# A change to a kernel

A Trainium2 kernel in Tile. Each change is traced through the code before it is run; then its result is given, and at the end why.

## The inputs

From the reference program:

~~~python
D_MODEL = 1024
BATCH = 1
SEQ = 256
DEPTH = 2
SSD_D_INNER = D_MODEL
SSD_HEADDIM = 64
SSD_HEADS = SSD_D_INNER // SSD_HEADDIM
SSD_GROUPS = 2
SSD_HPG = SSD_HEADS // SSD_GROUPS
SSD_STATE = 128
SSD_CONV = 4
SSD_CHUNK = 128
SSD_CONV_DIM = SSD_D_INNER + 2 * SSD_GROUPS * SSD_STATE
RET_HEADS = 4
RET_QK_DIM = 128
RET_HEAD_V = D_MODEL // RET_HEADS
RET_CHUNK = 128
ROPE_BASE = 10000.0
ATT_Q_HEADS = 16
ATT_KV_HEADS = 2
ATT_GROUP = ATT_Q_HEADS // ATT_KV_HEADS
ATT_HEAD_DIM = D_MODEL // ATT_Q_HEADS
WINDOW = 128
ATT_BLOCK = 128
REL_BUCKETS = 32
REL_MAX_EXACT = REL_BUCKETS // 2
REL_MAX_DIST = 128
N_BRANCH = 3
BRANCH_WIDTH = D_MODEL
D_FF = 2816
EPS = 1e-6
NEG = -1e30
IN_WIDTH = sum(IN_SPLIT_SIZES)
kernel_name = "hybrid_ssd_retention_swa_macaron"
~~~

The reference program's inputs, by name, type and shape:

~~~text
x: float32 [1, 256, 1024]
ffn1_pre_g: float32 [2, 1024]
ffn1_post_g: float32 [2, 1024]
w_ffn1_in: float32 [2, 1024, 5632]
w_ffn1_out: float32 [2, 2816, 1024]
mix_pre_g: float32 [2, 1024]
mix_post_g: float32 [2, 1024]
w_in: float32 [2, 1024, 10000]
conv_w: float32 [2, 4, 1536]
conv_b: float32 [2, 1536]
dt_bias: float32 [2, 16]
a_log: float32 [2, 16]
d_skip: float32 [2, 16]
ssd_norm_g: float32 [2, 1024]
ret_gn_g: float32 [2, 1024]
attn_sinks: float32 [2, 16]
rel_bias: float32 [32, 16]
b_gate: float32 [2, 3072]
w_branch: float32 [2, 3, 1024, 1024]
w_out: float32 [2, 1024, 1024]
ffn2_pre_g: float32 [2, 1024]
ffn2_post_g: float32 [2, 1024]
w_ffn2_in: float32 [2, 1024, 5632]
w_ffn2_out: float32 [2, 2816, 1024]
~~~

## The kernel

This version passes the check below. Parts that the changes do not touch are left out, as marked.

~~~python
import math
from contextlib import ExitStack
import numpy as np
import concourse.bass as bass
import concourse.tile as tile
from concourse import mybir
F32 = mybir.dt.float32
R = mybir.dt.float32r
AF = mybir.ActivationFunctionType
ALU = mybir.AluOpType
AX = mybir.AxisListType
P = 128
T = 256
NT = 2
D = 1024
DEPTH = 2
DFF = 2816
EPS = 1e-6
NEG = -1e30
KD = D // P
KF = DFF // P
NFC = DFF // 256
AK0, DT0, AQ0, RQ0, RK0 = 6672, 2560, 5648, 2576, 3088
RV0, RG0, XBC0, Z0, GATE0 = 3600, 4624, 1024, 0, 6928
WIN_COLS = [AQ0, AQ0 + 512, RQ0, RK0, RV0, RV0 + 512, XBC0, XBC0 + 512, XBC0 + 1024,
            RG0, RG0 + 512, GATE0 + 2 * D, GATE0 + 2 * D + 512, Z0, Z0 + 512,
            GATE0 + D, GATE0 + D + 512, GATE0, GATE0 + 512]
N4, N2, N1 = 17, 11, 6
class Trunk:
    def __init__(self, ctx, tc, A, last=None):
        self.tc, self.nc, self.A = tc, tc.nc, A
        pool = lambda name, bufs, **k: ctx.enter_context(tc.tile_pool(name=name, bufs=bufs, **k))
        self.const = pool("const", 1)
        self.big = pool("big", 1)
        self.rawp = pool("raw", 4)
        self.hlp = pool("hl", 8)
        self.gp = pool("gain", 3)
        self.sm = pool("small", 3)
        self.dram = pool("dram", 1, space=bass.MemoryType.DRAM)
        self.acc = pool("acc", 5, space=bass.MemoryType.PSUM)
        self.pst = pool("pst", 3, space=bass.MemoryType.PSUM)
        self.gens = []
    def t4(self, shape, dtype=F32, name="t4"):
        return self.big.tile([P] + shape, dtype, tag="t4", name=name, bufs=N4)
    def t2(self, shape, dtype=F32, name="t2"):
        return self.big.tile([P] + shape, dtype, tag="t2", name=name, bufs=N2)
    def t1(self, shape, dtype=F32, name="t1"):
        return self.big.tile([P] + shape, dtype, tag="t1", name=name, bufs=N1)
    def split(self, hi, lo, src):
        nc = self.nc
        nc.scalar.copy(out=hi, in_=src)
        nc.vector.tensor_tensor(out=lo, in0=src, in1=hi.bitcast(F32), op=ALU.subtract)
    def units(self, w_ap, u, width=512):
        nc = self.nc
        out = []
        for h in range(2):
            raw = self.rawp.tile([P, 2, width], F32, tag="raw", name="raw")
            nc.sync.dma_start(out=raw, in_=w_ap[2 * u + h].rearrange("p (k n) -> p k n", k=2))
            hl = self.hlp.tile([P, 2, 2, width], R, tag="hl", name="hl")
            self.split(hl[:, 0], hl[:, 1], raw)
            out += [(hl[:, 0, k], hl[:, 1, k]) for k in range(2)]
        return out
    def mm3(self, ps, xh, xl, wh, wl, start, stop):
        mm = self.nc.tensor.matmul
        mm(ps, xh, wl, start=start, stop=False)
        mm(ps, xh, wh, start=False, stop=False)
        mm(ps, xl, wh, start=False, stop=stop)
    def gemm(self, xT, t, slots, width=512):
        ps = self.acc.tile([P, 512], F32, tag="acc", name="acc")
        n = len(slots)
        ts = slice(t * P, t * P + P)
        for k, (wh, wl) in enumerate(slots):
            x = xT[k // 2]
            self.mm3(ps[:, :width], x[:, k % 2, 0, ts], x[:, k % 2, 1, ts], wh, wl, k == 0, k == n - 1)
        return ps
    def gain(self, name, l, off=0):
        g = self.gp.tile([P, D], F32, tag="gain", name="gain")
        self.nc.gpsimd.dma_start(out=g, in_=self.A[name][l, off:off + D].partition_broadcast(P))
        return g
    def small(self, n=1, name="s"):
        return self.sm.tile([P, n], F32, tag=f"sm{n}_{name}", name=name)
    def rstd(self, ss, eps):
        nc = self.nc
        v = self.small(1, "v")
        nc.vector.scalar_tensor_tensor(out=v, in0=ss[:, 0:1], scalar=eps, in1=ss[:, 1:2],
                                       op0=ALU.add, op1=ALU.add)
        r = self.small(1, "r")
        nc.gpsimd.tensor_tensor(out=r, in0=v, in1=self.mhalf, op=ALU.pow)
        return r
    def sumsq(self, parts, scale):
        ss = self.small(2, "ss")
        for i, p in enumerate(parts):
            j = self.t2([512], name="junk")
            self.nc.scalar.activation(out=j, in_=p, func=AF.Square, scale=scale, accum_out=ss[:, i:i + 1])
        return ss
    def transposed(self, dst, src, t):
        nc = self.nc
        ts = slice(t * P, t * P + P)
        n = src.shape[-1] // P
        for q in range(0, n, 4):
            m = min(4, n - q)
            ps = self.pst.tile([P, 4, P], F32, tag="pst", name="pT")
            for j in range(m):
                nc.tensor.transpose(ps[:, j], src[:, (q + j) * P:(q + j + 1) * P], self.ident)
            for j in range(0, m, 2):
                d = dst[(q + j) // 2]
                self.split(d[:, :, 0, ts], d[:, :, 1, ts], ps[:, j:j + 2])
    def new_T(self, n, name):
        return [self.t4([2, 2, T], R, name) for _ in range(n)]
    def prenorm(self, xT, t, g):
        nc = self.nc
        x = self.x
        r = self.rstd(self.sumsq([x[:, t, 0:512], x[:, t, 512:1024]], 1.0 / 32), EPS)
        xn = self.t4([D], name="xn")
        for i in range(2):
            s = slice(512 * i, 512 * i + 512)
            nc.vector.scalar_tensor_tensor(out=xn[:, s], in0=x[:, t, s], scalar=r, in1=g[:, s],
                                           op0=ALU.mult, op1=ALU.mult)
        self.transposed(xT, xn, t)
    def postnorm(self, t, ps, g, scale, eps):
        nc = self.nc
        x = self.x
        r = self.rstd(self.sumsq(ps, scale / 32), eps)
        tmp = self.t4([D], name="pn")
        for i in range(2):
            s = slice(512 * i, 512 * i + 512)
            nc.vector.scalar_tensor_tensor(out=tmp[:, s], in0=ps[i], scalar=r, in1=g[:, s],
                                           op0=ALU.mult, op1=ALU.mult)
            nc.vector.tensor_tensor(out=x[:, t, s], in0=x[:, t, s], in1=tmp[:, s], op=ALU.add)
    def pump(self, n=1):
        for _ in range(n):
            for g in list(self.gens):
                r = next(g, "done")
                if r == "done":
                    self.gens.remove(g)
                if r != "wait":
                    break
    def finish(self, g):
        for r in g:
            assert r != "wait"
        if g in self.gens:
            self.gens.remove(g)
    def copy(self, out, in_):
        self.flip = not getattr(self, "flip", False)
        if self.flip:
            self.nc.scalar.copy(out=out, in_=in_)
        else:
            self.nc.vector.tensor_copy(out=out, in_=in_)
    def pbank(self, dtype=F32):
        return self.pst.tile([P, 4, P], dtype, tag="pst", name="pb")
    def setup(self):
        nc, A = self.nc, self.A
        self.x = self.const.tile([P, NT, D], F32, name="x")
        for t in range(NT):
            nc.sync.dma_start(out=self.x[:, t], in_=A["x"][0, t * P:t * P + P])
        self.identr = self.const.tile([P, P], R, name="identr")
        ng = self.t1([P], name="ng")
        nc.gpsimd.dma_start(out=ng, in_=A["c_ident"])
        nc.vector.tensor_copy(out=self.identr, in_=ng)
        self.ident = self.identr.bitcast(F32)
        self.mhalf = self.const.tile([P, 1], F32, name="mhalf")
        nc.gpsimd.memset(self.mhalf, -0.5)
        ld = lambda n, shape: self.const_load(n, shape)
        self.triur = self.const.tile([P, P], R, name="triur")
        ng = self.t1([P], name="ng")
        nc.gpsimd.dma_start(out=ng, in_=A["c_triu"])
        nc.vector.tensor_copy(out=self.triur, in_=ng)
        self.triu = self.triur.bitcast(F32)
        self.ones = self.const.tile([P, 1], F32, name="ones")
        nc.gpsimd.memset(self.ones, 1.0)
        self.dmat = ld("c_dmat", [4, P])
        self.xi = ld("c_xi", [4, P])
        self.zeta = ld("c_zeta", [4])
        self.rope = ld("c_rope", [NT, 3, 64])
        self.revr = self.const.tile([P, P], R, name="revr")
        ng = self.t1([P], name="ng")
        nc.gpsimd.dma_start(out=ng, in_=A["c_rev"])
        nc.vector.tensor_copy(out=self.revr, in_=ng)
        self.negm = self.const.tile([P, P], R, name="negm")
        ng = self.t1([P], name="ng")
        nc.gpsimd.dma_start(out=ng, in_=A["c_negmask"])
        nc.vector.tensor_copy(out=self.negm, in_=ng)
        oh = self.t4([384], name="oh")
        nc.gpsimd.dma_start(out=oh[:32], in_=A["c_onehot"])
        rb = self.small(16, "rb")
        nc.gpsimd.dma_start(out=rb[:32], in_=A["rel_bias"])
        nr = self.t4([384], name="nr")
        nc.gpsimd.dma_start(out=nr[:16], in_=A["c_negrow"])
        ps = self.pst.tile([P, 512], F32, tag="pst", name="pb")
        nc.tensor.matmul(ps[:16, :384], rb[:32], oh[:32], start=True, stop=True)
        rows = self.t4([384], name="rows")
        nc.vector.tensor_tensor(out=rows[:16], in0=ps[:16, :384], in1=nr[:16], op=ALU.add)
        self.rows = self.dram.tile([16, 384], F32, name="rows")
        nc.gpsimd.dma_start(out=self.rows, in_=rows[:16])
    def const_load(self, n, shape):
        t = self.const.tile([P] + shape, F32, name=n)
        self.nc.gpsimd.dma_start(out=t, in_=self.A[n])
        return t
    def ffn(self, i, l):
        nc, A = self.nc, self.A
        gpre, gpost = self.gain(f"ffn{i}_pre_g", l), self.gain(f"ffn{i}_post_g", l)
        xT = self.new_T(4, "xT")
        for t in range(NT):
            self.prenorm(xT, t, gpre)
        hT = []
        for c in range(NFC):
            slots = self.units(A[f"w_ffn{i}_in"][l], 2 * c) + self.units(A[f"w_ffn{i}_in"][l], 2 * c + 1)
            d = self.new_T(1, "hT")
            hT += d
            for t in range(NT):
                ps = self.gemm(xT, t, slots)
                sl = self.t1([256], name="sl")
                nc.scalar.activation(out=sl, in_=ps[:, 0:256], func=AF.Silu)
                h = self.t1([256], name="h")
                nc.vector.tensor_tensor(out=h, in0=sl, in1=ps[:, 256:512], op=ALU.mult)
                self.transposed(d, h, t)
        slots = []
        for u in range(11):
            slots += self.units(A[f"w_ffn{i}_out"][l], u)
        y = {}
        for n in range(2):
            for t in range(NT):
                y[t, n] = self.gemm(hT, t, slots[n * KF:n * KF + KF])
                if n:
                    self.postnorm(t, [y[t, 0], y[t, 1]], gpost, 2.0, 4 * EPS)
    def bias_tile(self, h0):
        b = self.t4([4, 256], name="bias")
        src = bass.AP(self.rows.tensor, self.rows.offset + 384 * h0, [[1, P], [384, 4], [1, 256]])
        self.nc.gpsimd.dma_start(out=b, in_=src)
        return b
    def att_kv(self, t, ps):
        nc, S = self.nc, self.S
# ... lines 233 to 242 left out
        nc.scalar.copy(out=vn, in_=ps[:, P:2 * P])
        pT = self.pbank()
# ... lines 245 to 251 left out
        self.copy(S["av"][:, 1 - t], pv[:, 0])
    def att_q(self, g, t, ps):
        nc, S = self.nc, self.S
        ps = ps.rearrange("p (h d) -> p h d", h=8)
        qn = self.t4([8, 2, 64], R, "qn")
        nc.scalar.activation(out=qn[:, :, 0], in_=ps, func=AF.Copy, scale=0.125)
        nc.vector.scalar_tensor_tensor(out=qn[:, :, 1], in0=ps, scalar=0.125, in1=qn[:, :, 0].bitcast(F32),
                                       op0=ALU.mult, op1=ALU.subtract)
        q = self.t4([8, P], R, "qT")
        for h in range(0, 8, 4):
            pT = self.pbank(R)
            for j in range(4):
                nc.tensor.transpose(pT[:, j], qn[:, h + j].rearrange("p o d -> p (o d)"), self.identr)
            self.copy(q[:, h:h + 4], pT.bitcast(F32))
        S[f"aq{g}{t}"] = q
    def att(self):
        nc, S = self.nc, self.S
        while "aq00" not in S:
            yield "wait"
        kT, vt = S["kT"], S["av"]
        o = [self.t4([16, 64], name="oatt") for t in range(NT)]
        for g in range(2):
            while f"aq{g}1" not in S:
                yield "wait"
            qT = [S.pop(f"aq{g}{t}") for t in range(NT)]
            for hb in range(0, 8, 4):
                h0 = 8 * g + hb
                bias = self.bias_tile(h0)
                for t in range(NT):
                    w = P + t * P
                    ks = slice(T - w, T)
                    vo = 1 - t
                    s = self.t4([4, 256], name="s")[:, :, :w]
                    mx = self.small(4, "mx")
                    for j in range(0, 4, 2):
                        pS = self.pst.tile([P, 2, 256], F32, tag="pst", name="pS")
                        for i in range(2):
                            for hl in range(2):
                                nc.tensor.matmul(pS[:, i, :w], qT[t][:, hb + j + i], kT[:, g, hl, ks],
                                                 start=hl == 0, stop=hl == 1)
                        for i in range(2):
                            nc.vector.tensor_tensor_reduce(
                                out=s[:, j + i], in0=pS[:, i, :w], in1=bias[:, j + i, :w], scale=1.0,
                                scalar=self.sink[:, h0 + j + i:h0 + j + i + 1], op0=ALU.add, op1=ALU.max,
                                accum_out=mx[:, j + i:j + i + 1])
                        yield
                    nm = self.small(4, "nm")
                    nc.vector.tensor_scalar(out=nm, in0=mx, scalar1=-1.0, scalar2=None, op0=ALU.mult)
                    dn = self.small(4, "dn")
                    nc.vector.tensor_tensor(out=dn, in0=self.sink[:, h0:h0 + 4], in1=nm, op=ALU.add)
                    nc.scalar.activation(out=dn, in_=dn, func=AF.Exp)
                    l = self.small(4, "l")
                    for j in range(4):
                        nc.scalar.activation(out=s[:, j], in_=s[:, j], func=AF.Exp, bias=nm[:, j:j + 1],
                                             accum_out=l[:, j:j + 1])
                    nc.vector.tensor_tensor(out=l, in0=l, in1=dn, op=ALU.add)
                    rl = self.small(4, "rl")
                    nc.vector.reciprocal(out=rl, in_=l)
                    yield
                    pT = []
                    for b in range(t + 1):
                        pp = self.pbank()
                        for j in range(4):
                            nc.tensor.transpose(pp[:, j], s[:, j, b * P:b * P + P], self.ident)
                        pt = self.t2([4, P], name="pT")
                        self.copy(pt, pp)
                        pT.append(pt)
                    yield
                    po = self.pst.tile([P, 4, 64], F32, tag="pst", name="po")
                    for j in range(4):
                        for b in range(t + 1):
                            nc.tensor.matmul(po[:, j], pT[b][:, j], vt[:, vo + b, 64 * g:64 * g + 64],
                                             start=b == 0, stop=b == t)
                    nc.vector.tensor_tensor(out=o[t][:, h0:h0 + 4], in0=po,
                                            in1=rl.unsqueeze(2).to_broadcast([P, 4, 64]), op=ALU.mult)
                    yield
        for t in range(NT):
            S[f"y2{t}"] = o[t].rearrange("p h d -> p (h d)")
    def rotate(self, key, t, ps):
        nc, S = self.nc, self.S
        ps = ps.rearrange("p (h o d) -> p h o d", h=4, o=2)
        a = self.t2([4, 2, 64], name="ra")
        b = self.t2([4, 2, 64], name="rb")
        cs = self.rope[:, t]
        nc.vector.tensor_tensor(out=a, in0=ps, in1=cs[:, 0].unsqueeze(1).unsqueeze(1).to_broadcast([P, 4, 2, 64]),
                                op=ALU.mult)
        for o in range(2):
            nc.vector.tensor_tensor(out=b[:, :, o], in0=ps[:, :, 1 - o],
                                    in1=cs[:, 1 + o].unsqueeze(1).to_broadcast([P, 4, 64]), op=ALU.mult)
        nc.vector.tensor_tensor(out=a, in0=a, in1=b, op=ALU.add)
        a = a.rearrange("p h o d -> p h (o d)")
        pT = self.pbank()
        for h in range(4):
            nc.tensor.transpose(pT[:, h], a[:, h], self.ident)
        q = S[f"{key}{t}"] = self.t2([4, P], name=key)
        self.copy(q, pT)
        if key == "rq" and t == 1:
            S["qx"] = self.t2([4, P], name="qx")
            nc.vector.tensor_tensor(out=S["qx"], in0=q, in1=self.xi, op=ALU.mult)
        if key == "rk" and t == 0:
            S["kz"] = self.t2([4, P], name="kz")
            nc.vector.tensor_tensor(out=S["kz"], in0=a, in1=self.zeta.unsqueeze(2).to_broadcast([P, 4, P]),
                                    op=ALU.mult)
    def ret(self):
        nc, S = self.nc, self.S
        while "rk1" not in S:
            yield "wait"
        pm = []
        for t in range(NT):
# ... lines 361 to 368 left out
        while "rv11" not in S:
            yield "wait"
        v = [S["rv0"], S["rv1"]]
        kz, qx = S["kz"], S["qx"]
        kv = self.t4([4, 256], name="kv")
        for h in range(0, 4, 2):
            pk = self.pst.tile([P, 2, 256], F32, tag="pst", name="pk")
# ... lines 376 to 380 left out
        for t in range(NT):
            y = self.t4([D], name="yret")
            for n in range(2):
                while f"rg{n}{t}" not in S:
                    yield "wait"
                g = S.pop(f"rg{n}{t}")
                po = self.pst.tile([P, 2, 256], F32, tag="pst", name="po")
# ... lines 388 to 412 left out
            S[f"y1{t}"] = y
    def silu2(self, ps, dtype=F32, name="gz"):
        nc = self.nc
        g = self.t2([512], name=name)
        nc.scalar.activation(out=g, in_=ps, func=AF.Tanh, scale=0.5)
        nc.vector.scalar_tensor_tensor(out=g, in0=g, scalar=1.0, in1=ps, op0=ALU.add, op1=ALU.mult)
        return g
    def ssd_dt(self):
        nc, S = self.nc, self.S
        x = S["dt"]
        sm = lambda n: self.sm.tile([P, NT, 16], F32, tag="dt_" + n, bufs=1, name=n)
# ... lines 424 to 428 left out
        nc.vector.reciprocal(out=d, in_=d)
# ... lines 430 to 441 left out
        dah = self.sm.tile([P, 2, NT, 16], R, tag="dah", bufs=1, name="dah")
        self.split(dah[:, 0], dah[:, 1], da)
        pc = self.pst.tile([P, 512], F32, tag="pst", name="pc")
# ... lines 445 to 454 left out
    def conv(self, i, ps):
        nc, S = self.nc, self.S
        for j in range(2):
            b = 2 * i + j
            if b % 4 == 0:
                c4 = self.t4([4, T], name="xc")
                S.setdefault("blk", []).extend(c4[:, n] for n in range(4))
            p = ps[:, j]
            w = self.cw[:, b]
            a = self.t1([T], name="ca")
            nc.scalar.activation(out=a, in_=p, func=AF.Identity, bias=w[:, 4:5], scale=w[:, 3:4])
            for d in (1, 2, 3):
                nc.vector.scalar_tensor_tensor(out=a[:, d:], in0=p[:, :T - d], scalar=w[:, 3 - d:4 - d],
                                               in1=a[:, d:], op0=ALU.mult, op1=ALU.add)
            th = self.t1([T], name="th")
            nc.scalar.activation(out=th, in_=a, func=AF.Tanh)
            nc.vector.scalar_tensor_tensor(out=S["blk"][b], in0=th, scalar=1.0, in1=a, op0=ALU.add, op1=ALU.mult)
        S[f"xbc{i}"] = True
    def ssd(self):
        nc, S = self.nc, self.S
        while "dt" not in S:
            yield "wait"
        dt, dah, nacs, eo, dx = self.ssd_dt()
        yield
        while "xbc5" not in S:
            yield "wait"
        blk = S["blk"]
        xdt = [self.t4([16, 64], name="xdt") for t in range(NT)]
        xsd = [self.t4([16, 64], name="xsd") for t in range(NT)]
        for t in range(NT):
            for q in range(2):
                pp = self.pst.tile([P, 8, 64], F32, tag="pst", name="px")
# ... lines 487 to 495 left out
        B, C = blk[8:10], blk[10:12]
        bn = self.t1([2, P], name="bn")
        pp = self.pbank()
# ... lines 499 to 502 left out
        pp = self.pbank()
# ... lines 504 to 512 left out
        for g in range(2):
            ps = self.pst.tile([P, 512], F32, tag="pst", name="pp")
# ... lines 515 to 518 left out
        for t in range(NT):
            y = xsd[t].rearrange("p h d -> p (h d)")
            for g in range(2):
                L = self.t4([8, P], name="L")
# ... lines 523 to 536 left out
                py = self.pst.tile([P, 8, 64], F32, tag="pst", name="py")
# ... lines 538 to 541 left out
                if t:
                    po = self.pst.tile([P, 8, 64], F32, tag="pst", name="po")
# ... lines 544 to 550 left out
                while f"z{g}{t}" not in S:
                    yield "wait"
                ys = y[:, 512 * g:512 * g + 512]
                nc.vector.tensor_tensor(out=ys, in0=ys, in1=S.pop(f"z{g}{t}"), op=ALU.mult)
# ... lines 555 to 562 left out
    def mixer_consts(self, l):
        nc, A = self.nc, self.A
        c = lambda n, w: self.sm.tile([P] + w, F32, tag="mc_" + n, bufs=1, name=n)
        bc = lambda ap: ap.partition_broadcast(P)
        self.sink, self.ea, self.dsk, self.dtb = (c(n, [16]) for n in ("sink", "ea", "dsk", "dtb"))
        for t, n in ((self.sink, "attn_sinks"), (self.ea, "a_log"), (self.dsk, "d_skip"), (self.dtb, "dt_bias")):
            nc.gpsimd.dma_start(out=t, in_=bc(A[n][l]))
        nc.scalar.activation(out=self.ea, in_=self.ea, func=AF.Exp)
        self.cw = c("cw", [12, 5])
        nc.gpsimd.dma_start(out=self.cw, in_=A["w_conv"][l])
        nc.vector.tensor_scalar(out=self.cw, in0=self.cw, scalar1=0.5, scalar2=None, op0=ALU.mult)
    def mix(self, l):
        nc, A = self.nc, self.A
        self.mixer_consts(l)
        gpre, gret = self.gain("mix_pre_g", l), self.gain("ret_gn_g", l)
        self.gssd = self.gain("ssd_norm_g", l)
        S = self.S = {}
        xT = self.new_T(4, "xT")
        for t in range(NT):
            self.prenorm(xT, t, gpre)
        att, ret, ssd = self.att(), self.ret(), self.ssd()
        self.gens = [att, ret, ssd]
        W = lambda i: self.units(A["w_main"][l], 2 * i) + self.units(A["w_main"][l], 2 * i + 1)
        dtt = self.sm.tile([P, NT, 16], F32, tag="dt_x", bufs=1, name="dtx")
        slots = self.units(A["w_kvdt"][l], 0, 272) + self.units(A["w_kvdt"][l], 1, 272)
        for t in range(NT):
            ps = self.gemm(xT, t, slots, 272)
            nc.vector.tensor_tensor(out=dtt[:, t], in0=ps[:, 256:272], in1=self.dtb, op=ALU.add)
            self.att_kv(t, ps)
        S["dt"] = dtt
        self.pump(2)
        ci = 0
        for key in ("aq0", "aq1", "rq", "rk", "rv0", "rv1"):
            slots = W(ci)
            ci += 1
            for t in range(NT):
                ps = self.gemm(xT, t, slots)
                if key[:2] == "aq":
                    self.att_q(int(key[2]), t, ps)
                elif key[:2] == "rv":
                    n = int(key[2])
                    if n == 0:
                        S[f"rv{t}"] = self.t4([D], name="rv")
                    self.copy(S[f"rv{t}"][:, 512 * n:512 * n + 512], ps)
                    S[f"rv{n}{t}"] = True
                else:
                    self.rotate(key, t, ps)
                self.pump(NPUMP)
        for c in range(3):
            slots = W(ci)
            ci += 1
            for b in range(2):
                ps = self.acc.tile([P, 2, T], F32, tag="acc", name="xbc")
                for j in range(2):
                    cs = slice((2 * b + j) * P, (2 * b + j) * P + P)
                    for k, (wh, wl) in enumerate(slots):
                        x = xT[k // 2]
                        self.nc.tensor.matmul(ps[:, j], wl[:, cs], x[:, k % 2, 0], start=k == 0, stop=False)
                        self.nc.tensor.matmul(ps[:, j], wh[:, cs], x[:, k % 2, 0], start=False, stop=False)
                        self.nc.tensor.matmul(ps[:, j], wh[:, cs], x[:, k % 2, 1], start=False, stop=k == KD - 1)
                self.conv(2 * c + b, ps)
                self.pump(NPUMP)
        for n in range(2):
            slots = W(ci)
            ci += 1
            for t in range(NT):
                g = self.silu2(self.gemm(xT, t, slots))
                nc.vector.tensor_tensor(out=g, in0=g, in1=gret[:, 512 * n:512 * n + 512], op=ALU.mult)
                S[f"rg{n}{t}"] = g
                self.pump(NPUMP)
        acc = [self.t4([D], name="ysum") for t in range(NT)]
        for m, gen in ((2, att), (1, ret), (0, ssd)):
            if m == 1:
                for n in range(2):
                    slots = W(ci)
                    ci += 1
                    for t in range(NT):
                        S[f"z{n}{t}"] = self.silu2(self.gemm(xT, t, slots))
                        self.pump(NPUMP)
            bg = self.gain("b_gate", l, m * D)
            gate = {}
            for n in range(2):
                slots = W(ci)
                ci += 1
                for t in range(NT):
                    ps = self.gemm(xT, t, slots)
                    g = self.t2([512], name="gate")
                    nc.vector.tensor_tensor(out=g, in0=ps, in1=bg[:, 512 * n:512 * n + 512], op=ALU.add)
                    nc.scalar.activation(out=g, in_=g, func=AF.Tanh, scale=0.5)
                    gate[t, n] = g
                    self.pump(NPUMP)
            self.finish(gen)
            yT = self.new_T(4, "yT")
            for t in range(NT):
                self.transposed(yT, S[f"y{m}{t}"], t)
            slots = []
            for u in range(4):
                slots += self.units(A["w_branch"][l], 4 * m + u)
            for t in range(NT):
                for n in range(2):
                    ps = self.gemm(yT, t, slots[8 * n:8 * n + 8])
                    a = acc[t][:, 512 * n:512 * n + 512]
                    if m == 2:
                        nc.vector.scalar_tensor_tensor(out=a, in0=gate[t, n], scalar=1.0, in1=ps,
                                                       op0=ALU.add, op1=ALU.mult)
                    else:
                        g = gate[t, n]
                        nc.vector.scalar_tensor_tensor(out=g, in0=g, scalar=1.0, in1=ps,
                                                       op0=ALU.add, op1=ALU.mult)
                        nc.vector.tensor_tensor(out=a, in0=a, in1=g, op=ALU.add)
                    self.pump(NPUMP)
                if m == 0:
                    if t == 0:
                        ysT = self.new_T(4, "ysT")
                    self.transposed(ysT, acc[t], t)
        gpost = self.gain("mix_post_g", l)
        slots = []
        for u in range(4):
            slots += self.units(A["w_out"][l], u)
        for t in range(NT):
            y = [self.gemm(ysT, t, slots[8 * n:8 * n + 8]) for n in range(2)]
            self.postnorm(t, y, gpost, 1.0, 4 * EPS)
NPUMP = 2
def trunk(ctx, tc, A, stop=99):
    k = Trunk(ctx, tc, A)
    k.setup()
    n = 0
    for l in range(DEPTH):
        for f in (lambda: k.ffn(1, l), lambda: k.mix(l), lambda: k.ffn(2, l)):
            if n < stop:
                f()
            n += 1
    for t in range(NT):
        tc.nc.sync.dma_start(out=A["out"][0, t * P:t * P + P], in_=k.x[:, t])
def host(inputs):
    f = {n: np.asarray(v) for n, v in inputs.items()}
    out = {}
    def pack(w, width):
        return np.ascontiguousarray(w.reshape(DEPTH, -1, 2, P, width).transpose(0, 1, 3, 2, 4)).reshape(
            DEPTH, -1, P, 2 * width)
    for i in (1, 2):
# ... lines 704 to 752 left out
def kernel(**inputs):
    import concourse.bacc as bacc
    from concourse.bass_utils import run_bass_kernel_spmd
    arrays = host(inputs)
    nc = bacc.Bacc("TRN2", target_bir_lowering=False, num_devices=1)
    A = {n: nc.dram_tensor(n, a.shape, mybir.dt.from_np(a.dtype), kind="ExternalInput").ap()
         for n, a in arrays.items()}
    A["out"] = nc.dram_tensor("out", (1, T, D), F32, kind="ExternalOutput").ap()
    with tile.TileContext(nc) as tc:
        with ExitStack() as ctx:
            trunk(ctx, tc, A)
    return run_bass_kernel_spmd(nc, [arrays], core_ids=[0]).results[0]["out"]
~~~

## The check

Each version is built for the chip and then run in the instruction-level simulator with its race detector on. The run must end, and the outputs must be finite and agree with the reference within bounds. A version can fail by a data race, a semaphore race, a deadlock, NaN or inf, wrong values, a read of memory that it has not written, or a refusal by the build. The simulator fills memory that was never written with NaN and refuses most reads of bytes that still belong to an earlier tile. Tile gives a tile its slot at its first write; tiles of one tag take their slots in the order in which the code first writes them, while other ready work may be reordered; a deadlock over slots is found when the kernel is built. The race detector takes semaphore waits and drains, with what follows from them, as order. Queue order serves between TensorE's matmuls and transposes, except in the row-tile case below; on another engine it does not order a compute instruction's write after an earlier compute instruction's read, whatever the distance. It also counts as data races, when nothing orders them, two engines on one PSUM bank and 32-partition quadrant, reads included; two matmuls from different row tiles of one tiling mode into one bank and quadrant; and two Pool instructions in which different Q7 cores both read or both write the same 16 partitions, the cores being counted from each operand's start partition. A wait on an engine's compute instruction covers its earlier compute instructions. Most reads of SBUF or PSUM bytes last written under another tensor's name are refused, padding included.

## Change 1, to the kernel above

~~~diff
--- before.py
+++ after.py
@@ -25,7 +25,7 @@
 WIN_COLS = [AQ0, AQ0 + 512, RQ0, RK0, RV0, RV0 + 512, XBC0, XBC0 + 512, XBC0 + 1024,
             RG0, RG0 + 512, GATE0 + 2 * D, GATE0 + 2 * D + 512, Z0, Z0 + 512,
             GATE0 + D, GATE0 + D + 512, GATE0, GATE0 + 512]
-N4, N2, N1 = 17, 11, 6
+N4, N2, N1 = 17, 10, 6
 class Trunk:
     def __init__(self, ctx, tc, A, last=None):
         self.tc, self.nc, self.A = tc, tc.nc, A
@@ -90,7 +90,7 @@
     def sumsq(self, parts, scale):
         ss = self.small(2, "ss")
         for i, p in enumerate(parts):
-            j = self.t2([512], name="junk")
+            j = self.big.tile([P, 512], mybir.dt.bfloat16, tag="junk", bufs=1, name="junk")
             self.nc.scalar.activation(out=j, in_=p, func=AF.Square, scale=scale, accum_out=ss[:, i:i + 1])
         return ss
     def transposed(self, dst, src, t):
@@ -117,24 +117,25 @@
             nc.vector.scalar_tensor_tensor(out=xn[:, s], in0=x[:, t, s], scalar=r, in1=g[:, s],
                                            op0=ALU.mult, op1=ALU.mult)
         self.transposed(xT, xn, t)
-    def postnorm(self, t, ps, g, scale, eps):
+    def postnorm(self, t, ps, g, scale, eps, out=False):
         nc = self.nc
         x = self.x
+        yg = []
+        for i in range(2):
+            y = self.t2([512], name="yg")
+            nc.vector.tensor_tensor(out=y, in0=ps[i], in1=g[:, 512 * i:512 * i + 512], op=ALU.mult)
+            yg.append(y)
         r = self.rstd(self.sumsq(ps, scale / 32), eps)
-        tmp = self.t4([D], name="pn")
         for i in range(2):
             s = slice(512 * i, 512 * i + 512)
-            nc.vector.scalar_tensor_tensor(out=tmp[:, s], in0=ps[i], scalar=r, in1=g[:, s],
-                                           op0=ALU.mult, op1=ALU.mult)
-            nc.vector.tensor_tensor(out=x[:, t, s], in0=x[:, t, s], in1=tmp[:, s], op=ALU.add)
-    def pump(self, n=1):
-        for _ in range(n):
-            for g in list(self.gens):
-                r = next(g, "done")
-                if r == "done":
-                    self.gens.remove(g)
-                if r != "wait":
-                    break
+            nc.vector.scalar_tensor_tensor(out=x[:, t, s], in0=yg[i], scalar=r, in1=x[:, t, s],
+                                           op0=ALU.mult, op1=ALU.add)
+            if out:
+                nc.sync.dma_start(out=self.A["out"][0, t * P:t * P + P, s], in_=x[:, t, s])
+    def pump(self):
+        for g in list(self.gens):
+            if next(g, "done") == "done":
+                self.gens.remove(g)
     def finish(self, g):
         for r in g:
             assert r != "wait"
@@ -150,16 +151,22 @@
         return self.pst.tile([P, 4, P], dtype, tag="pst", name="pb")
     def setup(self):
         nc, A = self.nc, self.A
+        self.ready = False
         self.x = self.const.tile([P, NT, D], F32, name="x")
         for t in range(NT):
-            nc.sync.dma_start(out=self.x[:, t], in_=A["x"][0, t * P:t * P + P])
+            for i in range(2):
+                s = slice(512 * i, 512 * i + 512)
+                nc.sync.dma_start(out=self.x[:, t, s], in_=A["x"][0, t * P:t * P + P, s])
+        self.mhalf = self.const.tile([P, 1], F32, name="mhalf")
+        nc.gpsimd.memset(self.mhalf, -0.5)
         self.identr = self.const.tile([P, P], R, name="identr")
         ng = self.t1([P], name="ng")
         nc.gpsimd.dma_start(out=ng, in_=A["c_ident"])
         nc.vector.tensor_copy(out=self.identr, in_=ng)
         self.ident = self.identr.bitcast(F32)
-        self.mhalf = self.const.tile([P, 1], F32, name="mhalf")
-        nc.gpsimd.memset(self.mhalf, -0.5)
+    def tables(self):
+        nc, A = self.nc, self.A
+        self.ready = True
         ld = lambda n, shape: self.const_load(n, shape)
         self.triur = self.const.tile([P, P], R, name="triur")
         ng = self.t1([P], name="ng")
@@ -196,33 +203,43 @@
         t = self.const.tile([P] + shape, F32, name=n)
         self.nc.gpsimd.dma_start(out=t, in_=self.A[n])
         return t
-    def ffn(self, i, l):
+    def begin(self, gname, l):
+        g = self.gain(gname, l)
+        xT = self.new_T(4, "xT")
+        return xT, lambda t: self.prenorm(xT, t, g)
+    def ffn_out_slots(self, i, l):
+        return sum((self.units(self.A[f"w_ffn{i}_out"][l], u) for u in range(11)), [])
+    def close(self, order, gemm, gpost, scale, nxt):
+        y = {}
+        for n, t in order:
+            y[t, n] = gemm(n, t)
+            if n:
+                self.postnorm(t, [y[t, 0], y[t, 1]], gpost, scale, 4 * EPS, nxt is None)
+                if nxt:
+                    nxt(t)
+    def ffn(self, i, l, xT, nxt):
         nc, A = self.nc, self.A
-        gpre, gpost = self.gain(f"ffn{i}_pre_g", l), self.gain(f"ffn{i}_post_g", l)
-        xT = self.new_T(4, "xT")
-        for t in range(NT):
-            self.prenorm(xT, t, gpre)
-        hT = []
-        for c in range(NFC):
-            slots = self.units(A[f"w_ffn{i}_in"][l], 2 * c) + self.units(A[f"w_ffn{i}_in"][l], 2 * c + 1)
-            d = self.new_T(1, "hT")
-            hT += d
-            for t in range(NT):
-                ps = self.gemm(xT, t, slots)
-                sl = self.t1([256], name="sl")
-                nc.scalar.activation(out=sl, in_=ps[:, 0:256], func=AF.Silu)
-                h = self.t1([256], name="h")
-                nc.vector.tensor_tensor(out=h, in0=sl, in1=ps[:, 256:512], op=ALU.mult)
-                self.transposed(d, h, t)
-        slots = []
-        for u in range(11):
-            slots += self.units(A[f"w_ffn{i}_out"][l], u)
-        y = {}
-        for n in range(2):
-            for t in range(NT):
-                y[t, n] = self.gemm(hT, t, slots[n * KF:n * KF + KF])
-                if n:
-                    self.postnorm(t, [y[t, 0], y[t, 1]], gpost, 2.0, 4 * EPS)
+        gpost = self.gain(f"ffn{i}_post_g", l)
+        w = A[f"w_ffn{i}_in"][l]
+        hT, slots = [], {}
+        order = [(0, 0), (1, 0), (0, 1), (1, 1)] + [(c, t) for c in range(2, NFC) for t in range(NT)]
+        for c, t in order:
+            if c not in slots:
+                slots[c] = self.units(w, 2 * c) + self.units(w, 2 * c + 1)
+                hT += self.new_T(1, "hT")
+            ps = self.gemm(xT, t, slots[c])
+            sl = self.t1([256], name="sl")
+            nc.scalar.activation(out=sl, in_=ps[:, 0:256], func=AF.Silu)
+            h = self.t1([256], name="h")
+            nc.vector.tensor_tensor(out=h, in0=sl, in1=ps[:, 256:512], op=ALU.mult)
+            self.transposed(hT[c:c + 1], h, t)
+            if (c, t) == (2, 1) and not self.ready:
+                self.tables()
+        slots = self.ffn_out_slots(i, l)
+        nxT, nx = nxt() if nxt else (None, None)
+        self.close([(0, 0), (0, 1), (1, 0), (1, 1)],
+                   lambda n, t: self.gemm(hT, t, slots[n * KF:n * KF + KF]), gpost, 2.0, nx)
+        return nxT
     def bias_tile(self, h0):
         b = self.t4([4, 256], name="bias")
         src = bass.AP(self.rows.tensor, self.rows.offset + 384 * h0, [[1, P], [384, 4], [1, 256]])
@@ -264,67 +281,66 @@
                 nc.tensor.transpose(pT[:, j], qn[:, h + j].rearrange("p o d -> p (o d)"), self.identr)
             self.copy(q[:, h:h + 4], pT.bitcast(F32))
         S[f"aq{g}{t}"] = q
-    def att(self):
+    def att(self, g):
         nc, S = self.nc, self.S
-        while "aq00" not in S:
+        while f"aq{g}1" not in S:
             yield "wait"
         kT, vt = S["kT"], S["av"]
-        o = [self.t4([16, 64], name="oatt") for t in range(NT)]
-        for g in range(2):
-            while f"aq{g}1" not in S:
-                yield "wait"
-            qT = [S.pop(f"aq{g}{t}") for t in range(NT)]
-            for hb in range(0, 8, 4):
-                h0 = 8 * g + hb
-                bias = self.bias_tile(h0)
-                for t in range(NT):
-                    w = P + t * P
-                    ks = slice(T - w, T)
-                    vo = 1 - t
-                    s = self.t4([4, 256], name="s")[:, :, :w]
-                    mx = self.small(4, "mx")
-                    for j in range(0, 4, 2):
-                        pS = self.pst.tile([P, 2, 256], F32, tag="pst", name="pS")
-                        for i in range(2):
-                            for hl in range(2):
-                                nc.tensor.matmul(pS[:, i, :w], qT[t][:, hb + j + i], kT[:, g, hl, ks],
-                                                 start=hl == 0, stop=hl == 1)
-                        for i in range(2):
-                            nc.vector.tensor_tensor_reduce(
-                                out=s[:, j + i], in0=pS[:, i, :w], in1=bias[:, j + i, :w], scale=1.0,
-                                scalar=self.sink[:, h0 + j + i:h0 + j + i + 1], op0=ALU.add, op1=ALU.max,
-                                accum_out=mx[:, j + i:j + i + 1])
-                        yield
-                    nm = self.small(4, "nm")
-                    nc.vector.tensor_scalar(out=nm, in0=mx, scalar1=-1.0, scalar2=None, op0=ALU.mult)
-                    dn = self.small(4, "dn")
-                    nc.vector.tensor_tensor(out=dn, in0=self.sink[:, h0:h0 + 4], in1=nm, op=ALU.add)
-                    nc.scalar.activation(out=dn, in_=dn, func=AF.Exp)
-                    l = self.small(4, "l")
+        if g == 0:
+            S["o"] = [self.t4([16, 64], name="oatt") for t in range(NT)]
+        o = S["o"]
+        qT = [S.pop(f"aq{g}{t}") for t in range(NT)]
+        for hb in range(0, 8, 4):
+            h0 = 8 * g + hb
+            bias = self.bias_tile(h0)
+            for t in range(NT):
+                w = P + t * P
+                ks = slice(T - w, T)
+                vo = 1 - t
+                s = self.t4([4, 256], name="s")[:, :, :w]
+                mx = self.small(4, "mx")
+                for j in range(0, 4, 2):
+                    pS = self.pst.tile([P, 2, 256], F32, tag="pst", name="pS")
+                    for i in range(2):
+                        for hl in range(2):
+                            nc.tensor.matmul(pS[:, i, :w], qT[t][:, hb + j + i], kT[:, g, hl, ks],
+                                             start=hl == 0, stop=hl == 1)
+                    for i in range(2):
+                        nc.vector.tensor_tensor_reduce(
+                            out=s[:, j + i], in0=pS[:, i, :w], in1=bias[:, j + i, :w], scale=1.0,
+                            scalar=self.sink[:, h0 + j + i:h0 + j + i + 1], op0=ALU.add, op1=ALU.max,
+                            accum_out=mx[:, j + i:j + i + 1])
+                yield
+                nm = self.small(4, "nm")
+                nc.vector.tensor_scalar(out=nm, in0=mx, scalar1=-1.0, scalar2=None, op0=ALU.mult)
+                dn = self.small(4, "dn")
+                nc.vector.tensor_tensor(out=dn, in0=self.sink[:, h0:h0 + 4], in1=nm, op=ALU.add)
+                nc.scalar.activation(out=dn, in_=dn, func=AF.Exp)
+                l = self.small(4, "l")
+                for j in range(4):
+                    nc.scalar.activation(out=s[:, j], in_=s[:, j], func=AF.Exp, bias=nm[:, j:j + 1],
+                                         accum_out=l[:, j:j + 1])
+                nc.vector.tensor_tensor(out=l, in0=l, in1=dn, op=ALU.add)
+                rl = self.small(4, "rl")
+                nc.vector.reciprocal(out=rl, in_=l)
+                yield
+                pT = []
+                for b in range(t + 1):
+                    pp = self.pbank()
                     for j in range(4):
-                        nc.scalar.activation(out=s[:, j], in_=s[:, j], func=AF.Exp, bias=nm[:, j:j + 1],
-                                             accum_out=l[:, j:j + 1])
-                    nc.vector.tensor_tensor(out=l, in0=l, in1=dn, op=ALU.add)
-                    rl = self.small(4, "rl")
-                    nc.vector.reciprocal(out=rl, in_=l)
-                    yield
-                    pT = []
+                        nc.tensor.transpose(pp[:, j], s[:, j, b * P:b * P + P], self.ident)
+                    pt = self.t2([4, P], name="pT")
+                    self.copy(pt, pp)
+                    pT.append(pt)
+                yield
+                po = self.pst.tile([P, 4, 64], F32, tag="pst", name="po")
+                for j in range(4):
                     for b in range(t + 1):
-                        pp = self.pbank()
-                        for j in range(4):
-                            nc.tensor.transpose(pp[:, j], s[:, j, b * P:b * P + P], self.ident)
-                        pt = self.t2([4, P], name="pT")
-                        self.copy(pt, pp)
-                        pT.append(pt)
-                    yield
-                    po = self.pst.tile([P, 4, 64], F32, tag="pst", name="po")
-                    for j in range(4):
-                        for b in range(t + 1):
-                            nc.tensor.matmul(po[:, j], pT[b][:, j], vt[:, vo + b, 64 * g:64 * g + 64],
-                                             start=b == 0, stop=b == t)
-                    nc.vector.tensor_tensor(out=o[t][:, h0:h0 + 4], in0=po,
-                                            in1=rl.unsqueeze(2).to_broadcast([P, 4, 64]), op=ALU.mult)
-                    yield
+                        nc.tensor.matmul(po[:, j], pT[b][:, j], vt[:, vo + b, 64 * g:64 * g + 64],
+                                         start=b == 0, stop=b == t)
+                nc.vector.tensor_tensor(out=o[t][:, h0:h0 + 4], in0=po,
+                                        in1=rl.unsqueeze(2).to_broadcast([P, 4, 64]), op=ALU.mult)
+                yield
         for t in range(NT):
             S[f"y2{t}"] = o[t].rearrange("p h d -> p (h d)")
     def rotate(self, key, t, ps):
@@ -571,43 +587,52 @@
         self.cw = c("cw", [12, 5])
         nc.gpsimd.dma_start(out=self.cw, in_=A["w_conv"][l])
         nc.vector.tensor_scalar(out=self.cw, in0=self.cw, scalar1=0.5, scalar2=None, op0=ALU.mult)
-    def mix(self, l):
+    def mix(self, l, xT, nxt):
         nc, A = self.nc, self.A
         self.mixer_consts(l)
-        gpre, gret = self.gain("mix_pre_g", l), self.gain("ret_gn_g", l)
+        gret = self.gain("ret_gn_g", l)
         self.gssd = self.gain("ssd_norm_g", l)
         S = self.S = {}
-        xT = self.new_T(4, "xT")
-        for t in range(NT):
-            self.prenorm(xT, t, gpre)
-        att, ret, ssd = self.att(), self.ret(), self.ssd()
-        self.gens = [att, ret, ssd]
+        att, ret, ssd = [self.att(g) for g in range(2)], [self.ret()], [self.ssd()]
+        self.gens = att + ret + ssd
         W = lambda i: self.units(A["w_main"][l], 2 * i) + self.units(A["w_main"][l], 2 * i + 1)
-        dtt = self.sm.tile([P, NT, 16], F32, tag="dt_x", bufs=1, name="dtx")
-        slots = self.units(A["w_kvdt"][l], 0, 272) + self.units(A["w_kvdt"][l], 1, 272)
-        for t in range(NT):
-            ps = self.gemm(xT, t, slots, 272)
-            nc.vector.tensor_tensor(out=dtt[:, t], in0=ps[:, 256:272], in1=self.dtb, op=ALU.add)
+        dtx = self.sm.tile([P, NT, 16], F32, tag="dt_x", bufs=1, name="dtx")
+        skv = self.units(A["w_kvdt"][l], 0, 272) + self.units(A["w_kvdt"][l], 1, 272)
+        def kvdt(t):
+            ps = self.gemm(xT, t, skv, 272)
+            nc.vector.tensor_tensor(out=dtx[:, t], in0=ps[:, 256:272], in1=self.dtb, op=ALU.add)
             self.att_kv(t, ps)
-        S["dt"] = dtt
-        self.pump(2)
-        ci = 0
-        for key in ("aq0", "aq1", "rq", "rk", "rv0", "rv1"):
+        def main(key, t, slots):
+            ps = self.gemm(xT, t, slots)
+            n = int(key[2]) if len(key) > 2 else 0
+            if key[:2] == "aq":
+                self.att_q(n, t, ps)
+            elif key[:2] == "rv":
+                if n == 0:
+                    S[f"rv{t}"] = self.t4([D], name="rv")
+                self.copy(S[f"rv{t}"][:, 512 * n:512 * n + 512], ps)
+                S[f"rv{n}{t}"] = True
+            elif key[:2] == "rg":
+                g = self.silu2(ps)
+                nc.vector.tensor_tensor(out=g, in0=g, in1=gret[:, 512 * n:512 * n + 512], op=ALU.mult)
+                S[f"rg{n}{t}"] = g
+            elif key[0] == "z":
+                S[f"z{key[1]}{t}"] = self.silu2(ps)
+            else:
+                self.rotate(key, t, ps)
+            self.pump()
+        kvdt(0)
+        s0 = W(0)
+        main("aq0", 0, s0)
+        kvdt(1)
+        S["dt"] = dtx
+        main("aq0", 1, s0)
+        ci = 1
+        for key in ("aq1", "rq", "rk", "rv0", "rv1"):
             slots = W(ci)
             ci += 1
             for t in range(NT):
-                ps = self.gemm(xT, t, slots)
-                if key[:2] == "aq":
-                    self.att_q(int(key[2]), t, ps)
-                elif key[:2] == "rv":
-                    n = int(key[2])
-                    if n == 0:
-                        S[f"rv{t}"] = self.t4([D], name="rv")
-                    self.copy(S[f"rv{t}"][:, 512 * n:512 * n + 512], ps)
-                    S[f"rv{n}{t}"] = True
-                else:
-                    self.rotate(key, t, ps)
-                self.pump(NPUMP)
+                main(key, t, slots)
         for c in range(3):
             slots = W(ci)
             ci += 1
@@ -617,28 +642,22 @@
                     cs = slice((2 * b + j) * P, (2 * b + j) * P + P)
                     for k, (wh, wl) in enumerate(slots):
                         x = xT[k // 2]
-                        self.nc.tensor.matmul(ps[:, j], wl[:, cs], x[:, k % 2, 0], start=k == 0, stop=False)
-                        self.nc.tensor.matmul(ps[:, j], wh[:, cs], x[:, k % 2, 0], start=False, stop=False)
-                        self.nc.tensor.matmul(ps[:, j], wh[:, cs], x[:, k % 2, 1], start=False, stop=k == KD - 1)
+                        self.mm3(ps[:, j], wh[:, cs], wl[:, cs], x[:, k % 2, 0], x[:, k % 2, 1], k == 0, k == KD - 1)
                 self.conv(2 * c + b, ps)
-                self.pump(NPUMP)
-        for n in range(2):
+                self.pump()
+        for key in ("rg0", "rg1"):
             slots = W(ci)
             ci += 1
             for t in range(NT):
-                g = self.silu2(self.gemm(xT, t, slots))
-                nc.vector.tensor_tensor(out=g, in0=g, in1=gret[:, 512 * n:512 * n + 512], op=ALU.mult)
-                S[f"rg{n}{t}"] = g
-                self.pump(NPUMP)
+                main(key, t, slots)
         acc = [self.t4([D], name="ysum") for t in range(NT)]
-        for m, gen in ((2, att), (1, ret), (0, ssd)):
+        for m, gens in ((2, att), (1, ret), (0, ssd)):
             if m == 1:
-                for n in range(2):
+                for key in ("z0", "z1"):
                     slots = W(ci)
                     ci += 1
                     for t in range(NT):
-                        S[f"z{n}{t}"] = self.silu2(self.gemm(xT, t, slots))
-                        self.pump(NPUMP)
+                        main(key, t, slots)
             bg = self.gain("b_gate", l, m * D)
             gate = {}
             for n in range(2):
@@ -650,50 +669,52 @@
                     nc.vector.tensor_tensor(out=g, in0=ps, in1=bg[:, 512 * n:512 * n + 512], op=ALU.add)
                     nc.scalar.activation(out=g, in_=g, func=AF.Tanh, scale=0.5)
                     gate[t, n] = g
-                    self.pump(NPUMP)
-            self.finish(gen)
+                    self.pump()
+            for g in gens:
+                self.finish(g)
             yT = self.new_T(4, "yT")
             for t in range(NT):
                 self.transposed(yT, S[f"y{m}{t}"], t)
-            slots = []
-            for u in range(4):
-                slots += self.units(A["w_branch"][l], 4 * m + u)
-            for t in range(NT):
-                for n in range(2):
-                    ps = self.gemm(yT, t, slots[8 * n:8 * n + 8])
-                    a = acc[t][:, 512 * n:512 * n + 512]
-                    if m == 2:
-                        nc.vector.scalar_tensor_tensor(out=a, in0=gate[t, n], scalar=1.0, in1=ps,
-                                                       op0=ALU.add, op1=ALU.mult)
-                    else:
-                        g = gate[t, n]
-                        nc.vector.scalar_tensor_tensor(out=g, in0=g, scalar=1.0, in1=ps,
-                                                       op0=ALU.add, op1=ALU.mult)
-                        nc.vector.tensor_tensor(out=a, in0=a, in1=g, op=ALU.add)
-                    self.pump(NPUMP)
-                if m == 0:
-                    if t == 0:
-                        ysT = self.new_T(4, "ysT")
+            slots = sum((self.units(A["w_branch"][l], 4 * m + u) for u in range(4)), [])
+            if m == 0:
+                ysT = self.new_T(4, "ysT")
+            order = [(n, t) for n in range(2) for t in range(NT)]
+            if m == 0:
+                order = [(n, t) for t in range(NT) for n in range(2)]
+            for n, t in order:
+                ps = self.gemm(yT, t, slots[8 * n:8 * n + 8])
+                a = acc[t][:, 512 * n:512 * n + 512]
+                g = gate[t, n]
+                if m == 2:
+                    nc.vector.scalar_tensor_tensor(out=a, in0=g, scalar=1.0, in1=ps, op0=ALU.add, op1=ALU.mult)
+                else:
+                    nc.vector.scalar_tensor_tensor(out=g, in0=g, scalar=1.0, in1=ps, op0=ALU.add, op1=ALU.mult)
+                    nc.vector.tensor_tensor(out=a, in0=a, in1=g, op=ALU.add)
+                self.pump()
+                if m == 0 and n == 1:
                     self.transposed(ysT, acc[t], t)
         gpost = self.gain("mix_post_g", l)
-        slots = []
-        for u in range(4):
-            slots += self.units(A["w_out"][l], u)
-        for t in range(NT):
-            y = [self.gemm(ysT, t, slots[8 * n:8 * n + 8]) for n in range(2)]
-            self.postnorm(t, y, gpost, 1.0, 4 * EPS)
-NPUMP = 2
+        slots = sum((self.units(A["w_out"][l], u) for u in range(4)), [])
+        nxT, nx = nxt() if nxt else (None, None)
+        self.close([(0, 0), (1, 0), (0, 1), (1, 1)],
+                   lambda n, t: self.gemm(ysT, t, slots[8 * n:8 * n + 8]), gpost, 1.0, nx)
+        return nxT
 def trunk(ctx, tc, A, stop=99):
     k = Trunk(ctx, tc, A)
     k.setup()
-    n = 0
+    xT, nx = k.begin("ffn1_pre_g", 0)
+    for t in range(NT):
+        nx(t)
+    phases = []
     for l in range(DEPTH):
-        for f in (lambda: k.ffn(1, l), lambda: k.mix(l), lambda: k.ffn(2, l)):
-            if n < stop:
-                f()
-            n += 1
-    for t in range(NT):
-        tc.nc.sync.dma_start(out=A["out"][0, t * P:t * P + P], in_=k.x[:, t])
+        phases += [(lambda l=l, **a: k.ffn(1, l, **a), "ffn1_pre_g", l), (lambda l=l, **a: k.mix(l, **a), "mix_pre_g", l),
+                   (lambda l=l, **a: k.ffn(2, l, **a), "ffn2_pre_g", l)]
+    phases = phases[:stop]
+    for n, (f, _, _) in enumerate(phases):
+        nxt = None
+        if n + 1 < len(phases):
+            nxt = lambda n=n: k.begin(*phases[n + 1][1:])
+        xT = f(xT=xT, nxt=nxt)
 def host(inputs):
     f = {n: np.asarray(v) for n, v in inputs.items()}
     out = {}
@@ -758,7 +779,7 @@
     A = {n: nc.dram_tensor(n, a.shape, mybir.dt.from_np(a.dtype), kind="ExternalInput").ap()
          for n, a in arrays.items()}
     A["out"] = nc.dram_tensor("out", (1, T, D), F32, kind="ExternalOutput").ap()
-    with tile.TileContext(nc) as tc:
+    with tile.TileContext(nc, schedule_with_timeline_sim=True) as tc:
         with ExitStack() as ctx:
             trunk(ctx, tc, A)
     return run_bass_kernel_spmd(nc, [arrays], core_ids=[0]).results[0]["out"]
~~~

### Trace

1. The hunks, in order.
   - `N2` goes from 11 to 10 (tag t2).
   - `sumsq` junk becomes a bf16 tile with its own tag and one buffer.
   - `postnorm` multiplies PSUM by the gain into two t2 tiles `yg`, then updates x in one op. It optionally stores each half of x.
   - `pump` steps every generator once.
   - `setup` splits the x load, and most constants move to `tables`.
   - `begin`, `close` and `ffn_out_slots` are new. The next phase's prenorm runs inside the closing loop (tags t4, gain, pst).
   - `ffn` visits (0,0),(1,0),(0,1),(1,1) first (tag hl).
   - `att` becomes one generator per g, with one yield after both score pairs (t4, t2, pst, small).
   - `mix` interleaves `kvdt` with aq0, adds `main`, and routes xbc through `mm3`. Branch order changes.
   - `trunk` chains the phases. The context gains `schedule_with_timeline_sim=True`.

2. Space and the junk tile. t2 loses 2 KiB per partition and junk takes 512 x 2 = 1 KiB, so the total falls. ScalarE may write bf16 to SBUF, and the sum goes to `ss`, which is F32, so the accumulation stays fp32. Nothing reads junk. With one buffer, successive writes come from one engine and Tile orders them.

3. `postnorm` arithmetic. `in0=ps[i], in1=g[...]` has one PSUM input and one SBUF input, which VectorE allows. Then `in0=yg[i], scalar=r, in1=x[:, t, s]` with mult, add gives x + ps·g·r, as before. ScalarE's Square and VectorE's product read the same bank. Could that collide? The Trainium skill's PSUM page says reads against reads do count as a collision, but both accesses go through one acc tile, and Tile serializes two engines on one bank of a tensor. No conflict.

4. Names and moved constants. Who writes what the first ffn reads? `prenorm` needs `mhalf` and `ident`, and both remain in `setup`. `tables` runs at `(c, t) == (2, 1)` of the first ffn, before `mix`. Its t4 temporaries are three tiles (oh, nr, rows) beside xT 4 and hT 3: 10 of 17. The first mix comes later, so rope, dmat, negm and rows exist by then.

5. hl slots, 8 buffers. One `units` call makes 2 tiles. In ffn, chunks 0 and 1 hold 4 + 4 = 8. Chunk 2 needs 4 more, and (0,1) precedes (2,0), so chunk 0 is released. Middle chunks alternate 4 and 4. In mix, `skv` 4 plus `s0` 4 is 8, and W(1) follows `kvdt(1)`, which ends `skv`. `w_out` takes 8 tiles, all of them live together in `close`: exactly 8.

6. ffn output: 22 tiles, 11 for each n. gemm(0,0) cannot reach its ninth tile until gemm(0,1) has read the first. Is that a deadlock? The two gemms write different acc tiles, acc has 5 slots, and other ready work may be reordered, so (0,1) can advance beside (0,0). For n=1, `postnorm` and `nxt(0)` now sit between (1,0) and (1,1). Does (1,1) depend on them? It reads hT and slots and takes the fourth of five acc tiles, so nothing it needs comes from them. The interleaving stays possible.

7. t4 in that close: hT 11, nxT 4 and at most two xn make 17, within `N4`. gain in the same place: gpost and the next pre gain, two of three. At mix start gret and gssd reuse the ended pre and post gains, and b_gate takes the ended mix_pre.

8. Keys and column order in mix. ci runs aq0 0, aq1 1, rq 2, rk 3, rv 4–5, xbc 6–8, rg 9–10, gate2 11–12, z 13–14, gate1 15–16, gate0 17–18, matching `WIN_COLS`. "z0" has length 2, so n=0, but its branch uses `key[1]`. "rq" falls to `rotate`. For xbc, `mm3(ps, wh, wl, x0, x1)` issues wh·x1, wh·x0, wl·x0: the same three products, with start on the first and stop on the last.

9. Pump schedule. After aq0 t=0 every generator waits (aq01, aq11, rk1 and dt are missing). Pump 2, after `kvdt(1)` and aq0 t=1: att(0) takes step 1, ssd its dt step. att(1) starts at pump 4. Each att has 16 steps, so att(0) ends at pump 18 and att(1) at 20. ret starts at pump 8. ssd passes xbc5 at pump 18.

10. t4 under concurrent generators. It is taken that kT uses one t4 slot; att_kv is left out.
    - Pump 4: xT 4, kT 1, aq 4, bias 2, s up to 2, so 13.
    - Pump 12: xT 4, kT 1, aq01/aq10/aq11, oatt 2, rv 2, bias 2, s 1, so 15; kv makes 16.
    - Pumps 13–17 with xc 1 to 3: at most 16.
    - Pump 18: xT 4, oatt 2, rv 2, kv 1, s 1, xc 3, so 13. xdt 1 and xsd 1 make 15. Pump 20: xT 4, oatt 2, rv 2, kv 1, xc 3, yret 1, xdt 2 and xsd 2 make 17. kT ended with att(1) step 13 at pump 17. It fits with nothing spare.
    Left-out ssd lines could add a tile, which the printed code does not show.

11. The yT of m=2: xT 4, oatt 2, yret 2, xdt 2, xsd 2, prev 1, L 1, one xc and yT 4 make 19. oatt[0] has been fully transposed when yT[3] is first written, so one slot comes back, and the transposes of oatt[1] do not need yT[3] and can run ahead of its first write, which gives back another. If ret were still unfinished, its remaining readers of rv and kv show no need of a new t4 after yret and could run ahead. At m=1: xT 4, yret 2, xdt 1, xsd 2, xc 1, ysum 2, prev 1, yT 4 make 17, with yret[0] freed likewise.

12. t2 with 10 slots. At pump 8: rq0, rq1, qx, rk0, kz, rk1 plus pT 2 is 8; a pm tile would make 9. At gates of m=2 there are 4 gates beside the remaining rg tiles and qx. At gates of m=1 there are 4 gates plus z01 and z11, which ssd reads only in its pass for t=1. Junk no longer takes one of these. The ssd and ret temporaries are left out, so the exact total cannot be formed. No printed line exceeds 10.

13. small and pst. mx, nm, dn, l and rl have 3 buffers each, and two att generators hold two. pS takes two pst banks, each read by VectorE into an s already granted, so the banks return.

14. Generators at `finish`. Both att generators are past all waits (aq keys present), all rg exist before ret is finished, and all z before ssd. `S["o"]` is made by att(0) at pump 2, before att(1) reads it. y2 is set early by att(0), but it is read only after both finish. The last phase has nxt None, so `nx` is None and `postnorm` stores each half after its update.

15. Weighing. No wrong operand, unwritten read or unordered access was found. The riskiest new access is xsd[1]'s first write at pump 20, the 17th t4 tile. It is closed by att(1) step 13 ending kT, bias and aq11 before it. The remaining danger is a slot deadlock in unseen ret or ssd lines. The forecast is a pass.

Verdict before the run: it passes the check (chance of passing: 70 in 100).

### Result

The version passed the check.

## Why change 1 passed

A near version read memory that it had not written, or went out of bounds:

~~~text
RuntimeError: Attempt to read data for sbuf tensor dtx_1663 (id: 268) accessed memory that's partially uninitialized
~~~

From that version to this one:

~~~diff
--- before.py
+++ after.py
@@ -597,9 +597,9 @@
         self.gens = att + ret + ssd
         W = lambda i: self.units(A["w_main"][l], 2 * i) + self.units(A["w_main"][l], 2 * i + 1)
-        S["dt"] = self.sm.tile([P, NT, 16], F32, tag="dt_x", bufs=1, name="dtx")
+        dtx = self.sm.tile([P, NT, 16], F32, tag="dt_x", bufs=1, name="dtx")
         skv = self.units(A["w_kvdt"][l], 0, 272) + self.units(A["w_kvdt"][l], 1, 272)
         def kvdt(t):
             ps = self.gemm(xT, t, skv, 272)
-            nc.vector.tensor_tensor(out=S["dt"][:, t], in0=ps[:, 256:272], in1=self.dtb, op=ALU.add)
+            nc.vector.tensor_tensor(out=dtx[:, t], in0=ps[:, 256:272], in1=self.dtb, op=ALU.add)
             self.att_kv(t, ps)
         def main(key, t, slots):
@@ -626,4 +626,5 @@
         main("aq0", 0, s0)
         kvdt(1)
+        S["dt"] = dtx
         main("aq0", 1, s0)
         ci = 1
~~~

The easiest place to break is the handover of `dtx` to the ssd generator. The change interleaves `kvdt(0)`, `main("aq0", 0, s0)`, `kvdt(1)`, and `main` ends in `self.pump()`, which steps every generator. `ssd` is held only by `while "dt" not in S`; past it, `ssd_dt` takes `x = S["dt"]`, the tile for both values of t. `S["dt"] = dtx` stands after `kvdt(1)`, so at the first pump the key is missing and ssd waits. At the second pump both `dtx[:, 0]` and `dtx[:, 1]` have been written.

The near version put the tile into `S` at its creation. Its first pump came after `kvdt(0)` alone, so the wait passed and `ssd_dt` was emitted before the write of `dtx[:, 1]`. Its message names a `dtx` tile "partially uninitialized", which fits one half written. The reading lines of `ssd_dt` are left out, so the exact read is only likely.

The rule comes from the code: once a generator's key is set, the generator must not be stepped until the last write the key announces is emitted, because a read emitted earlier has no write to wait for. The original kernel ran `kvdt`'s work for both t before `S["dt"] = dtt` and before any pump.

On a chip. No chip run of this version is shown, and a pass in the simulator leaves that open.

The trace in hindsight. The forecast was right. Step 9 decides it: after aq0 t=0 "dt" is "missing", and pump 2 comes "after `kvdt(1)`". Step 15 nevertheless ranked a t4 slot as riskiest.

Step 10, "at most 16", is false. At pump 14, with the trace's own kv, att(0) step 13 writes its s while xT 4, kT 1, aq01, aq11, oatt 2, rv 2, kv 1, bias 2, xc 1 and att(1)'s s are live: 17, which still fits.

Step 10, "step 13 at pump 17", is false: att(1) starts at pump 4, so step 13 is pump 16. Step 15, the last read of its s, is then emitted in pump 18 before ssd's step, so the 15 counted there is one too high: by the trace's other items it is 14.

Step 13, "an s already granted", is false for the first pS: the first VectorE read of it is also the first write of s, and s gets its slot only there.

Steps 10 to 12 rested partly on left-out ret, ssd and att_kv lines. The pass settles the doubt about a slot deadlock.

To carry over. When a change moves generator steps between the writes of a shared tile's parts, check that the key the generator waits on is set only after the last part's write is emitted, not when the tile is created.
